# A change to a kernel

A Trainium2 kernel in raw Bass. Each change is traced through the code before it is run; then its result is given, and at the end why.

## The inputs

From the reference program:

~~~python
D_MODEL = 1024
BATCH = 1
SEQ = 256
DEPTH = 2
MEM_LEN = 256
RNN_WIDTH = D_MODEL
RNN_BLOCKS = 4
RNN_BLOCK = RNN_WIDTH // RNN_BLOCKS
CONV_WIDTH = 4
LRU_C = 8.0
HEAD_DIM = 64
N_Q_HEADS = D_MODEL // HEAD_DIM
N_KV_HEADS = 2
GROUP = N_Q_HEADS // N_KV_HEADS
ATTN_WIDTH = N_Q_HEADS * HEAD_DIM
KV_WIDTH = N_KV_HEADS * HEAD_DIM
WINDOW = 128
BLOCK = 128
ROPE_THETA = 500000.0
ROT_DIM = HEAD_DIM // 4
IN_COLS = 2 * RNN_WIDTH + ATTN_WIDTH + 2 * KV_WIDTH + 2 * D_MODEL
CROSS_HEADS = 4
CROSS_HEAD_DIM = D_MODEL // CROSS_HEADS
CROSS_WIDTH = CROSS_HEADS * CROSS_HEAD_DIM
D_FF = -(-8 * D_MODEL // (3 * 256)) * 256
LN_EPS = 1e-5
DEEPNORM_ALPHA = (2 * DEPTH) ** 0.25
DEEPNORM_BETA = (8 * DEPTH) ** -0.25
NEG_INF = -1e30
DEPTH_2 = 1
GRID_W = 64
CTX_LEN = 256
MIX_W = D_MODEL
NA_HEADS = 8
NA_HEAD_DIM = 64
NA_W = NA_HEADS * NA_HEAD_DIM
NA_KH = 8
NA_KW = 16
SGU_GROUPS = 8
SGU_W = MIX_W - NA_W
SGU_GROUP_DIM = SGU_W // SGU_GROUPS
SGU_CHUNK = 128
N_GROUPS = 4
def setup_inputs(seed=0):
    out = dict(first_inputs(seed))
    for name, value in second_inputs(seed + 1).items():
        if name != "x":
            out[name + "_2"] = value
    return out
def setup_inputs(seed=0):
    import zlib
    import numpy as np
    out = dict(_drawn_inputs(seed))
    spreads = {}
    factors = {'conv_b': 6.834,
     'b_rg': 42.13,
     'b_ig': 28.933,
     'sinks': 8.0,
     'q_gain_2': 8.0,
     'k_gain_2': 8.0,
     'rpb_2': 8.0,
     'sgu_ln_2': 200.0,
     'sgu_b_2': 200.0,
     'out_gain_2': 70.4,
     'rg_b_2': 200.0,
     're_b_2': 200.0,
     'rg_w_2': 5.676,
     're_w_2': 6.408,
     'w1_2': 4.788,
     'w3_2': 4.336,
     'w2_2': 4.396}
    for name, (base, spread) in spreads.items():
        noise = np.random.default_rng([zlib.crc32(name.encode()), seed]).standard_normal(out[name].shape)
        drawn = base * np.exp(spread * noise) if base else spread * noise
        out[name] = __import__('jax').numpy.asarray(drawn.astype(out[name].dtype))
    for name, factor in factors.items():
        out[name] = (out[name] * factor).astype(out[name].dtype)
    return out
~~~

## The kernel

This version passes the check below. Parts that the changes do not touch are left out, as marked.

~~~python
from contextlib import ExitStack
import numpy as np
import concourse.bass as bass
from concourse import mybir
F = mybir.dt.float32
R = mybir.dt.float32r
ALU = mybir.AluOpType
ACT = mybir.ActivationFunctionType
AX = mybir.AxisListType
S = 256
D = 1024
DEPTH = 2
# ... lines 13 to 17 left out
NEXP = 16
NFAR = NEXP - 2
# ... lines 20 to 27 left out
    def wide(name, l, col, rows=1024):
        for r in range(0, rows, 512):
            plan.append((name, l, r, 512, ((col, 512),)))
    def mlp(a, a2, b, l, n, split, beside=()):
# ... lines 32 to 81 left out
class Queue:
    def __init__(self, sem):
        self.sem, self.n, self.items, self.seen = sem, 0, [], {}
    def wait(self, tokens):
        for t in tokens:
            if t is None:
                continue
            if isinstance(t, list):
                self.wait(t)
                continue
            sem, value = t
            if self.seen.get(id(sem), 0) < value:
                self.seen[id(sem)] = value
                self.items.append(lambda e, sem=sem, value=value: e.wait_ge(sem, value))
    def put(self, fn, waits, inc=True):
        self.wait(waits)
        if inc:
            self.n += 1
            sem = self.sem
            self.items.append(lambda e: fn(e).then_inc(sem, 1))
            return (sem, self.n)
        self.items.append(fn)
        return None
    def last(self):
        return (self.sem, self.n)
def build(nc, ins, outs):
    ctx = ExitStack()
    with ctx:
        def sb(name, shape, dt=F):
            return ctx.enter_context(nc.sbuf_tensor(name, shape, dt))
        def sem(name):
            return ctx.enter_context(nc.semaphore(name))
        raw = sb("raw", [128, RAW, 2048])
        whs = sb("whs", [128, SPL, 2048], R)
        wls = sb("wls", [128, SPL, 2048], R)
        h = sb("h", [128, 2, D])
        P0 = [sb(f"P0{k}", [128, 8, S], R) for k in "hl"]
        P1 = [sb(f"P1{k}", [128, 8, S], R) for k in "hl"]
        memT = sb("memT", [128, 8, S])
        arena = sb("arena", [128, 6144])
        lnb = sb("lnb", [128, 2, D])
        ident = sb("ident", [128, 128])
        smask = sb("smask", [128, 256])
        rope = sb("rope", [128, 2, 2, 8])
        vec = sb("vec", [128, 2 * NVEC + 66])
        sink = sb("sink", [128, DEPTH, 16])
        sp8 = sb("sp8", [128, 2, 16])
        sm = sb("sm", [128, 704])
        mhalf = sb("mhalf", [128, 8])
        rw = sb("rw", [128, 8, 20])
        rwh = sb("rwh", [128, 8, 20], R)
        rwl = sb("rwl", [128, 8, 20], R)
        pos = sb("pos", [128, 2, 4])
        sel = sb("sel", [2, 128])
        row = sb("row", [2, 512])
        allone = sb("allone", [128, 128])
        flag = sb("flag", [128, 1], mybir.dt.int32)
        offi = sb("offi", [128, 16], mybir.dt.int32)
        tail_room = ctx.enter_context(ExitStack())
        tail = tail_room.enter_context(nc.sbuf_tensor("tail", [128, 10240 - 6144], F))
        end = tail_room.enter_context(nc.sbuf_tensor("end", [128, 16896 - 14336], F))
        mid_room = ctx.enter_context(ExitStack())
        mid = [mid_room.enter_context(nc.sbuf_tensor("mid", [128, 14336 - 10240], F))]
        banks = [ctx.enter_context(nc.psum_tensor(f"bank{i}", [128, 512], F)) for i in range(8)]
        PE, AC, VE, GP = (Queue(sem(n)) for n in ("s_pe", "s_act", "s_dve", "s_pool"))
        SP = Queue(None)
        s_raw = [sem(f"s_raw{i}") for i in range(RAW + 2)]
        s_out = sem("s_out")
        def arr(off, *shape):
            n = 1
            for x in shape:
                n *= x
            home, o = next((x, o) for x, o in ((end, 14336), (mid[0], 10240), (tail, 6144), (arena, 0)) if off >= o)
            v = home[:, off - o:off - o + n]
            if len(shape) == 2:
                v = v.rearrange("p (a b) -> p a b", a=shape[0])
            if len(shape) == 3:
                v = v.rearrange("p (a b c) -> p a b c", a=shape[0], b=shape[1])
            return v
        def mm(out, lhsT, rhs, start, stop, *w, inc=False, skip=False):
            return PE.put(lambda e: e.matmul(out, lhsT, rhs, start=start, stop=stop, skip_group_check=skip), w, inc)
        def tr(out, in_, *w, inc=False):
            n = in_.shape[0]
            return PE.put(lambda e: e.transpose(out, in_, ident[0:n, 0:n]), w, inc)
        def act(out, in_, func, *w, bias=0.0, scale=1.0, acc=None):
            if acc is None:
                return AC.put(lambda e: e.activation(out, in_, func, bias=bias, scale=scale), w)
            return AC.put(lambda e: e.activation(out, in_, func, bias=bias, scale=scale, accum_out=acc), w)
        def tt(out, a, b, op, *w):
            return VE.put(lambda e: e.tensor_tensor(out, a, b, op), w)
        def ts(out, a, s1, s2, op0, op1, *w):
            if s2 is None:
                return VE.put(lambda e: e.tensor_scalar(out, a, s1, None, op0), w)
            return VE.put(lambda e: e.tensor_scalar(out, a, s1, s2, op0, op1), w)
        def stt(out, a, s, b, op0, op1, *w):
            return VE.put(lambda e: e.scalar_tensor_tensor(out, a, s, b, op0, op1), w)
        def red(out, a, op, *w):
            return VE.put(lambda e: e.tensor_reduce(out, a, AX.X, op), w)
        def vcopy(out, a, *w):
            return VE.put(lambda e: e.tensor_copy(out, a), w)
        def recip(out, a, *w):
            return VE.put(lambda e: e.reciprocal(out, a), w)
        def gtt(out, a, b, op, *w):
            return GP.put(lambda e: e.tensor_tensor(out, a, b, op), w)
        def bcast(ap, n):
            return bass.AP(ap.tensor, ap.offset, [list(x) for x in ap.ap] + [[0, n]])
        def bcast_mid(ap, n):
            d = [list(x) for x in ap.ap]
            return bass.AP(ap.tensor, ap.offset, [d[0], [0, n]] + d[1:])
        def load(dst, src, *w, s=None):
            q = sem(s)
            SP.wait(w)
            SP.items.append(lambda e: e.dma_start(dst, src).then_inc(q, 16))
            return (q, 16)
        def rows_of(ap, n, off=0):
            return bass.AP(ap.tensor, off, [[0, 128], [1, n]])
        def now():
            return [VE.last(), AC.last(), PE.last(), GP.last()]
        def f32(ap):
            return ap.bitcast(F)
# ... lines 202 to 205 left out
        def split(pair, src, *w, free=None, mul=None):
            hi, lo = pair
            a = act(hi, src, ACT.Copy, list(w), free, scale=1.0 if mul is None else mul)
            if mul is None:
                return tt(lo, src, f32(hi), ALU.subtract, a)
            return stt(lo, src, mul, f32(hi), ALU.mult, ALU.subtract, a)
# ... lines 212 to 217 left out
        for n, u in enumerate(plan):
            if u[0] not in WHOLE and (u[0] != "w_ada_2" or n in summed):
                split_no[n] = len(order)
                order.append(n)
        slots = [(whs[:, i, :], wls[:, i, :]) for i in range(SPL)]
        slot_of = {}
        used = [None] * SPL
        until = {SPL: [u[0] for u in plan].index("w1_2")}
        raw_free = [None] * NU
        raws, raw_first = [raw[:, i, :] for i in range(RAW)], [None] * RAW
# ... lines 228 to 234 stand in the diff
        def raw_of(n):
            return raws[raw_slot[n][0]]
# ... lines 237 to 246 stand in the diff
                raw_count[i] += 1
                raw_slot[n] = (i, raw_count[i])
                SP.items.append(lambda e, n=n, i=i, to=raws[i]: e.dma_start(to, ins["ws"][n]).then_inc(s_raw[i], 16))
        def split_half():
            i = state["split"]
            if i >= len(order) or order[i] >= state["dma"]:
                return False
            n = order[i]
            f = state["half"]
            if n in summed:
                tok = modulate_half(n, f)
                state["half"] = 1 - f
                if f:
                    state["split"] += 1
                    raw_free[n] = tok
                    emit_dma()
                return True
            if n not in slot_of:
                ready_ = [j for j, x in enumerate(used) if n < until.get(j, NU) and (x is None or spl_free[x] is not None)]
                if not ready_:
                    return False
                j = min(ready_, key=lambda j: NU if used[j] is None else used[j])
                free = state["start"] if used[j] is None else spl_free[used[j]]
                used[j] = i
                slot_of[n] = (j, free)
            j, free = slot_of[n]
            c = slice(f * 1024, (f + 1) * 1024)
            tok = split([x[:, c] for x in slots[j]], raw_of(n)[:, c], here(n), free=free)
            state["half"] = 1 - f
            if f:
                state["split"] += 1
                split_tok[n] = [split_tok[n], tok]
                raw_free[n] = tok
                emit_dma()
            else:
                split_tok[n] = tok
# ... lines 283 to 286 left out
        def feed(k):
            for _ in range(k):
                split_half()
        def take(name, k):
            while state["take"] in summed:
                state["take"] += 1
            n = state["take"]
# ... lines 294 to 339 left out
        def to_fm(src, t, ks, dst, *w, free=None, scale=None, shift=None, mul=None, tb=(7, 6), tmp=None, off=0, k0=0, early=False):
            tok, todo = [], []
# ... lines 342 to 381 left out
        def gemm_tm(name, srcs, bank_of, evac, cols=512, by_src=False, units=None, keep=False, fine=False, mid=None):
# ... lines 383 to 386 left out
            for ui, i in ([(u, i) for i in range(len(srcs)) for u in range(last + 1)] if by_src else
                          [(u, i) for u in range(last + 1) for i in range(len(srcs))]):
                n, w, tok = units[ui]
# ... lines 390 to 425 left out
        def smv(off, n):
            return sm[:, off:off + n]
        L = {"lnb": None, "P1": None, "h": [[c_h[0]], [c_h[1]]]}
# ... lines 429 to 478 left out
        A = {"row": None}
# ... lines 480 to 485 left out
        def modulate_quarters(c, b):
            for ui in range(2):
                n, w, tok = take("w_ada_2", 4)
# ... lines 489 to 497 left out
        def norm_turn(l, which, rs, gb, dst, free, first, b, b2):
# ... lines 499 to 501 left out
            if first is None:
                first = norm_fm(l, which, 0, rs, dst, free, False)
# ... lines 504 to 508 left out
            second = norm_fm(l, which, 1, rs, dst, free, False)
# ... lines 510 to 567 left out
        A_GATE = 10240
# ... lines 569 to 591 left out
        def mem_setup():
            M = {}
            toks = []
            for t in range(2):
                tok, p = to_fm(ctm[:, t, :], t, range(8), memT, c_mem, tb=(5, 4))
# ... lines 597 to 599 left out
        def mixer(l, ready, phase):
# ... lines 601 to 605 left out
            C = {}
# ... lines 607 to 659 left out
            def gates(name, dst, vb, key):
                n, w, tok = take(name, 8)
# ... lines 662 to 678 left out
            def recurrence():
                for f in range(8):
                    a1 = act(tn[:, f, :], ra[:, f, :], ACT.Tanh, C["r"], phase, c_sp,
                             scale=sp8[:, 0, 8 * l + f:8 * l + f + 1])
                    a2 = act(ra[:, f, :], ra[:, f, :], ACT.Exp, a1, scale=sp8[:, 1, 8 * l + f:8 * l + f + 1])
                    if f % 2:
                        s_ = slice(f - 1, f + 1)
                        g1 = gtt(gi[:, s_, :], gi[:, s_, :], xc[:, s_, :], ALU.mult, C["i"], conv[f], conv[f - 1])
                        g2 = tt(xc[:, s_, :], ra[:, s_, :], ra[:, s_, :], ALU.mult, a2, g1, C["gpe"])
# ... lines 688 to 703 left out
            def gate_evac(which, c):
                def evac(t, bank, m):
                    C["sg"] = act(sg[:, which, t, c * 512:(c + 1) * 512], bank[:, :], ACT.Tanh, m, phase, C["rot"],
                                  scale=0.5)
# ... lines 708 to 720 left out
            def attention():
# ... lines 722 to 726 left out
                tok = []
# ... lines 728 to 871 left out
            free = L["P1"]
# ... lines 873 to 880 left out
        def cross(l, C, xt):
# ... lines 882 to 897 left out
            def attend():
                pt = {}
                ptfree = [None, None]
                def scores(t, hp):
# ... lines 902 to 917 left out
                    for j in range(2):
                        X[(t, hp)] = ts(Pb[:, o + j, :], Pb[:, o + j, :], den[:, o + j:o + j + 1], None, ALU.mult, None, v)
# ... lines 920 to 930 left out
                def weigh(hd):
# ... lines 932 to 940 left out
                    a = split(part(P1, slice(None), slice(2 * hd, 2 * hd + 2)), ps, m, free=L["P1"])
# ... lines 942 to 957 left out
            at = attend()
            next(at)
            side.append(at)
            finish_side()
            gb = load_ln(l, 2)
            rs = {}
            oT = [[X[("o", hd)] for hd in range(2)], [X[("o", hd)] for hd in range(2, 4)]]
            src = [(P1, t, oT) for t in range(2)]
# ... lines 966 to 971 stand in the diff
            return norm_turn(l, 2, rs, gb, P0, xfree, early[0], 0, 1)
        def mlp(nch, up, down, ready, gate, held=True):
            hb = arr(0, 4, 256)
            sb_ = arr(1024, 4, 256)
            start = now()
            done = {}
            def turn_hidden(c):
# ... lines 979 to 985 left out
                a = split(part(P1, slice(None), slice(2 * p, 2 * p + 2)),
                          banks[7][:, :].rearrange("p (a b) -> p a b", a=2), m, free=[start, done.get(("B", c - 2))])
                bankfree[7] = [a]
                done[("hT", c)] = a
            def up_chunk(c):
                units = [take(up, 4) for _ in range(2)]
                for ui, t in ((0, 0), (0, 1), (1, 0), (1, 1)):
                    b = 4 + (2 * c + t) % 3
                    n, w, tok = units[ui]
                    for kk in range(4):
                        k = ui * 4 + kk
                        m = mm3(banks[b][:, :], part(P0, slice(None), k, slice(t * 128, (t + 1) * 128)),
                                part(w, slice(None), kk), k == 0, k == 7, tok,
# ... lines 999 to 1007 left out
                    a = act(sb_[:, i, :], banks[b][:, 0:256], ACT.Silu, m, start, done.get(("hid", c - 2, t)))
                    if gate is None:
                        v = tt(hb[:, i, :], sb_[:, i, :], banks[b][:, 256:512], ALU.mult, a, done.get(("tr", c - 2)))
                    else:
                        v = stt(hb[:, i, :], sb_[:, i, :], gate(c, t), banks[b][:, 256:512], ALU.mult, ALU.mult,
                                a, done.get(("tr", c - 2)))
                    bankfree[b] = [v]
                    done[("hid", c, t)] = v
                    if t == 1:
                        if c == nch - 1 and held:
                            state["hold"] = True
                        release(n, m)
                    tick()
            def down_chunk(c):
# ... lines 1022 to 1024 left out
                n, w, tok = take(down, 2)
                for t in range(2):
                    for hf in range(2):
                        b = 2 * hf + t
                        for k in range(2):
                            m = mm3(banks[b][:, :], part(P1, slice(None), 2 * p + k, slice(t * 128, (t + 1) * 128)),
                                    part(w, slice(None), k, slice(hf * 512, (hf + 1) * 512)), c == 1 and k == 0,
                                    c == nch and k == 1, tok, done[("hT", c - 1)],
                                    bankfree[b] if c == 1 else None, inc=(k == 1))
                        done[("acc", t, hf)] = m
                    if t == 0 and c == nch - 1 and held:
                        turn_hidden(c)
                        feed(2)
                done[("B", c - 1)] = m
                release(n, m)
                if c == nch - 1 and held:
                    feed(2)
# ... lines 1042 to 1047 stand in the diff
            L["P1"] = PE.last()
            return done
        sq = arr(4096, D)
        ctxr = memT[:, :, :].rearrange("p a b -> p (a b)").rearrange("p (t d) -> p t d", t=2)
        cn = []
        cT = []
        ss, rs_ = smv(200, 8), smv(208, 8)
        Q = {"sq": None}
        def rms_rows(i, src, n, dst, *w):
            a = act(sq[:, 0:n], src, ACT.Square, list(w), Q["ph"], Q["sq"], acc=ss[:, i:i + 1])
            Q["sq"] = a
            v = ts(ss[:, i:i + 1], ss[:, i:i + 1], 1.0 / n, EPS, ALU.mult, ALU.add, a)
            g = gtt(rs_[:, i:i + 1], ss[:, i:i + 1], mhalf[:, 0:1], ALU.pow, v)
            return ts(dst, src, rs_[:, i:i + 1], None, ALU.mult, None, g, list(w), Q["ph"])
        hT = [to_fm(h[:, t, :], t, range(8), P0, c_h[t])[0] for t in range(2)]
        pump()
        c_sp = softplus_setup()
        c_rws = split((rwh[:, :, :], rwl[:, :, :]), rw[:, :, :], c_rw)
        for l in range(DEPTH):
            C, tok = mixer(l, hT, now())
            if l == DEPTH - 1:
                c_ctx = load(ctxr, ins["ctx"].rearrange("a (t p) d -> p (a t) d", p=128), C["attn_end"], s="d_ctx")
            tok = cross(l, C, tok)
            if l == DEPTH - 1:
                Q["ph"] = now()
                def ctx_rows():
                    for t in range(2):
                        cn.append(rms_rows(2 + t, ctxr[:, t, :], D, ctxr[:, t, :], c_ctx))
                        yield
                side.append(ctx_rows())
# ... lines 1078 to 1080 left out
                def ctx_fm():
                    yield
                    for t in range(2):
                        for g in range(2):
                            c_ctxfm.append(to_fm(ctxr[:, t, :], t, range(4 * g, 4 * g + 4), cT, cn[t], A["cols", 0],
                                                 scale=cols[:, 24:32], shift=cols[:, 16:24], tb=(7,),
                                                 free=C["attn_end"], tmp=arr(5120, 1024))[0])
                            yield
                            yield
                side.append(ctx_fm())
            gb = load_ln(l, 3)
            A["start", l] = now()
            done = mlp(NFC, "ffn_wi", "ffn_wo", tok, None)
            rs = {}
            N = {}
            if l < DEPTH - 1:
                ln_all(rs, done)
                hT = norm_turn(l, 3, rs, gb, P0, PE.last(), None, 4, 5)
        ph = [L["P1"], c_ctxfm[-1], PE.last()]
        slots.append(tuple(p[:, :, :].rearrange("p a b -> p (a b)") for p in P1))
        used.append(None)
        state["start"] = [L["P1"]]
        gab = lnb
        rb = smv(400, 20)
        c_rb = [load(smv(400, 4), rows_of(ins["rg_b"], 4), C["attn_end"], s="d_rb0"),
                load(smv(404, 16), rows_of(ins["re_b"], 16), C["attn_end"], s="d_rb1")]
        xs = arr(0, 2, D)
# ... lines 1108 to 1118 left out
        feed(1)
        for t in range(2):
            v = ts(ss[:, t:t + 1], ss[:, t:t + 1], 1.0 / D, EPS, ALU.mult, ALU.add, R_[t])
            R_[t] = gtt(rs_[:, t:t + 1], ss[:, t:t + 1], mhalf[:, 0:1], ALU.pow, v)
        feed(1)
        for t in range(2):
            xn.append(ts(xs[:, t, :], h[:, t, :], rs_[:, t:t + 1], None, ALU.mult, None, R_[t], ph))
        c_gab = [load(gab[:, i, :], rows_of(ins["b_ada"], D, o), L["lnb"], s=f"d_gab{i}")
                 for i, o in enumerate((2048, 5120))]
        feed(2)
        kT, vt, qT = arr(6144, 4, 512), arr(8192, 4, 512), arr(5120, 4, 256)
        sqb = arr(4096, 512)
# ... lines 1131 to 1133 left out
        ub, vb = arr(14336, 2, 512), arr(15872, 2, 512)
        Z = {}
        def rms_heads(i, bank, m, dst, gain, kcol):
            ps = bank[:, :].rearrange("p (a b) -> p a b", a=8)
            a = act(sqb, bank[:, :], ACT.Square, m, ph, Z.get("sq", Q["sq"]))
            s8, r8 = smv(216 + 8 * (i % 2), 8), smv(232 + 8 * (i % 2), 8)
            v = red(s8, sqb.rearrange("p (a b) -> p a b", a=8), ALU.add, a)
# ... lines 1141 to 1160 left out
        def x_fm():
            for t in range(2):
                xT[t] += to_fm(xs[:, t, :], t, range(8), P0, xn[t], scale=cols[:, 8:16], shift=cols[:, 0:8],
                               free=ph, tb=(5, 4), tmp=arr(5120, 1024))[0]
# ... lines 1165 to 1208 left out
        def attention2():
            ex, pt = {}, {}
            sfree, ptfree = [None] * 4, [None] * 3
            items = [(t, hd) for t in range(2) for hd in range(8)]
# ... lines 1213 to 1300 left out
        def gate_u(t):
            m, free = Z["um", t]
# ... lines 1303 to 1352 left out
        for c in range(2):
            state["slow"] = c == 1
            if c == 0:
                cst = arr(2048, 384)
                c_cst = load(cst, ins["cst"], Q["ph"], s="d_cst")
# ... lines 1358 to 1360 left out
        for t in range(2):
            fT.append(to_fm(xs[:, t, :], t, range(8), P0, xn_[t], scale=cols[:, 40:48], shift=cols[:, 32:40],
                            free=[yfree, A["cols", 1]], tmp=arr(A_GATE, 1024))[0])
# ... lines 1364 to 1370 left out
        rows = [p[:, :, :].rearrange("p a b -> p (a b)").rearrange("p (t d) -> p t d", t=2) for p in P1]
# ... lines 1372 to 1382 left out
        gate = smv(424, 32)
# ... lines 1384 to 1403 left out
        v = tt(t16, lg[:, :, 4:20].rearrange("p a (b c) -> p a b c", b=4), bcast(oh, 4), ALU.mult, v)
        for g in range(4):
            v = vcopy(w4, t16[:, :, 0, :], v) if g == 0 else tt(w4, w4, t16[:, :, g, :], ALU.add, v)
        v = red(s1, w4, ALU.max, v)
        inv = smv(550, 2)
        v = softmax4(e4, w4, inv, v)
        v = tt(e4, e4, bcast(inv, 4), ALU.mult, v)
        v = first_max(o1, e4, v)
        v = stt(w4, o1, -2.0, e4, ALU.mult, ALU.add, v)
        v = first_max(o2, w4, v)
        v = tt(o1, o1, o2, ALU.add, v)
        def spread(dst, e_, v):
            p0 = list(e_.ap[0])
            a = bass.AP(e_.tensor, e_.offset, [p0, [4, 2], [0, 4], [1, 4]])
            b = bass.AP(oh.tensor, oh.offset, [p0, [4, 2], [1, 4], [0, 4]])
            return tt(dst.rearrange("p (t g e) -> p t g e", t=2, g=4), a, b, ALU.mult, v)
        mask, slot, cmax, gs = smv(336, 32), smv(368, 32), smv(552, 1), smv(304, 16)
        vm = spread(mask, o1, v)
        v = tt(o1, o1, e4, ALU.mult, vm)
        v = red(s1, o1, ALU.add, v)
        v = recip(s2, s1, v)
        v = tt(s2, s2, ptop, ALU.mult, v)
        v = tt(o1, o1, bcast(s2, 4), ALU.mult, v)
        v_gate = spread(gate, o1, v)
        state["slow"] = False
        tri, ones, iota = cst[:, 0:128], cst[:, 128:256], cst[:, 256:384]
        for dst, pairs in ((0, ((tri, 0),)), (1, ((ones, 0), (tri, 1))), (2, ((ones, 0), (ones, 1)))):
            for j, (a, t) in enumerate(pairs):
                m = mm(banks[4][:, 16 * dst:16 * dst + 16], a, mask[:, 16 * t:16 * t + 16], j == 0, j == len(pairs) - 1,
                       vm, c_cst, bankfree[4], inc=(j == len(pairs) - 1))
        v = stt(slot, banks[4][:, 0:32], 1.0, mask, ALU.add, ALU.mult, m)
        v1_ = red(cmax, banks[4][:, 32:48], ALU.max, m)
        bankfree[4] = [v, v1_]
        cnt, ends, begins, place = smv(96, 16), smv(112, 16), smv(128, 16), smv(144, 32)
        first, second = smv(176, 2), smv(178, 2)
        c_ = vcopy(cnt, banks[4][:, 32:48], m)
        bankfree[4] = [v, v1_, c_]
        d_ = VE.put(lambda e: e.tensor_tensor_scan(ends, ones[:, 0:16], cnt, 0.0, ALU.mult, ALU.add), [c_, c_cst])
        d_ = tt(begins, ends, cnt, ALU.subtract, d_)
        v_off = vcopy(offi[:, :], begins, d_)
        v_flag = ts(flag[:, :], cmax, 128.0, None, ALU.is_le, None, v1_)
        place3 = place.rearrange("p (t e) -> p t e", t=2)
        d_ = tt(place3, mask.rearrange("p (t e) -> p t e", t=2), bcast_mid(begins, 2), ALU.mult, v_off)
        d_ = tt(place, place, slot, ALU.add, d_, v)
        a_ = red(first, place3, ALU.max, d_)
        d_ = red(second, place3, ALU.add, d_)
        v_place = tt(second, second, first, ALU.subtract, a_, d_)
        v_slot = ts(slot, slot, -1.0, None, ALU.add, None, v, v_place)
        def finish(done, T={}):
            fo = [arr(4096 + 512 * i, 512) for i in range(4)]
            for t in range(2):
                for n in range(2):
                    s_ = slice(n * 512, (n + 1) * 512)
                    o = fo[2 * n + t]
                    v = tt(o, banks[2 * n + t][:, :], gab[:, 1, s_], ALU.mult, done[("acc", t, n)], A["rows", 1])
                    v = tt(h[:, t, s_], h[:, t, s_], o, ALU.add, v, T.get(("h", t)))
                SP.wait([v])
                SP.items.append(lambda e, t=t: e.dma_start(outs[0][0, t * 128:(t + 1) * 128, :], h[:, t, :])
                                .then_inc(s_out, 16))
            SP.wait([c_sel])
            SP.items.append(lambda e: e.wait_ge(s_out, 32))
        mid_room.close()
        tail_room.close()
        Pm = sb("Pm", [128, 2, 128], R)
        Pall = sb("Pall", [128, 2, 512], R)
# ... lines 1469 to 1474 stand in the diff
        landing = sb("landing", [128, 2, 2048])
        start = now()
        Back = sb("Back", [128, 2, 256], R)
        def sparse():
            hb, sb_ = arr(0, 2, 256), arr(1024, 2, 256)
            T, done = {}, {}
            xall = [arr(2432, 5, 640), memT[:, :, :].rearrange("p a b -> p (a b)")[:, 0:1920].rearrange("p (a b) -> p a b", a=3)]
            count = arr(5632, 512)
            parts = ((0, 0, 5), (1, 5, 8))
            def g_(*key):
                return T.get(key)
            def onehot(e):
                for t in range(2):
                    T["P", e] = ts(Pm[:, t, :], iota, slot[:, 16 * t + e:16 * t + e + 1], None, ALU.is_equal, None,
                                   v_slot, c_cst, start, g_("PT", e - 1))
            def gather():
                z = [GP.put(lambda e, x=x: e.memset(x[:, :, 512:640], 0.0), [start]) for x in xall]
                for j in range(4):
                    n_ = ts(count[:, j * 128:(j + 1) * 128], iota, float(128 * j + 1), None, ALU.add, None, c_cst, start)
                for t in range(2):
                    p_ = ts(Pall[:, t, :], count, first[:, t:t + 1], None, ALU.is_equal, None, n_, v_place, start)
                    p_ = stt(Pall[:, t, :], count, second[:, t:t + 1], f32(Pall[:, t, :]), ALU.is_equal, ALU.add, p_)
                for k in range(8):
                    for i in range(4):
                        t, p = i // 2, i % 2
                        m = mm(banks[k][:, :], rows[p][:, t, k * 128:(k + 1) * 128], Pall[:, t, :], i == 0, i == 3,
# ... lines 1501 to 1504 left out
                    T["all", k] = v
                T["zero"], T["rows"] = z, m
# ... lines 1507 to 1510 left out
            def begin(q, e):
                q.items.append(lambda g: begin_at.__setitem__(
                    (id(q), e), g.value_load(offi[0:1, e:e + 1], min_val=0, max_val=512)))
            def pick(e):
                begin(AC, e)
                begin(VE, e)
                for i, k0, k1 in parts:
                    hi, lo = part(x_of(e), slice(None), slice(k0, k1))
                    def place_of(q, i=i):
                        return xall[i][:, :, bass.ds(begin_at[id(q), e], 128)]
                    a = AC.put(lambda g, hi=hi, at=place_of: g.activation(hi, at(AC), ACT.Copy, bias=0.0, scale=1.0),
                               [[T["all", k] for k in range(k0, k1)], T["zero"], p0_free, T["rows"], g_("up", e - 2)])
                    v = VE.put(lambda g, hi=hi, lo=lo, at=place_of: g.tensor_tensor(lo, at(VE), f32(hi), ALU.subtract),
                               [a, T["zero"], [T["all", k] for k in range(k0, k1)], g_("up", e - 2)])
                    T["x", e, i] = v
# ... lines 1526 to 1532 stand in the diff
                a = red(both[:, 0:2], at3, ALU.max, v)
                v = red(both[:, 2:4], at3, ALU.add, v)
                v = stt(both[:, 2:4], both[:, 2:4], float(NEXP - 2), both[:, 0:2], ALU.add, ALU.subtract, v, a)
                g = tt(hit3, at3, bcast(both[:, 0:2], 16), ALU.is_equal, v)
                g = tt(hit, hit, gate, ALU.mult, g, v_gate)
                g1 = red(share[:, 0:2], hit3, ALU.add, g)
                g2 = red(share[:, 2:4], gate3, ALU.add, v_gate)
# ... lines 1540 to 1565 stand in the diff
            def turn_onehot(e):
                for t in range(2):
                    tr(banks[7][:, 256 + t * 128:384 + t * 128], f32(Pm[:, t, :]), T["P", e], bankfree[7])
                for t in range(2):
                    m = mm(banks[7][:, 0:1], f32(Pm[:, t, :]), gate[:, 16 * t + e:16 * t + e + 1], t == 0, t == 1,
                           v_gate, inc=(t == 1))
                T["PT", e] = m
                a = act(back(e % 2), banks[7][:, 256:512].rearrange("p (a b) -> p a b", a=2), ACT.Copy, m, start)
                T["B", e] = a
                a = act(gs[:, e:e + 1], banks[7][:, 0:1], ACT.Copy, m)
                T["gs", e] = a
                bankfree[7] = [a]
            def up(c):
                e, i, b = c // 2, c % 2, (4, 5, 0)[c % 3]
                for ui, (n, w, tok) in enumerate([take("w1_2", 4) for _ in range(2)]):
                    for kk in range(4):
                        k = 4 * ui + kk
                        m = mm3(banks[b][:, :], part(x_of(e), slice(None), k), part(w, slice(None), kk),
# ... lines 1584 to 1593 stand in the diff
                if e < NFAR:
                    v = tt(hb[:, i, :], sb_[:, i, :], banks[b][:, 256:512], ALU.mult, w)
                else:
                    v = stt(hb[:, i, :], sb_[:, i, :], gs[:, e:e + 1], banks[b][:, 256:512], ALU.mult, ALU.mult, w,
                            T["gs", e])
                bankfree[b] = [v]
                T["hid", c] = v
                release(n, m)
                feed(1)
            def turn_hidden(c):
                i = c % 2
                for k in range(2):
                    m = tr(banks[7][:, k * 128:(k + 1) * 128], hb[:, i, k * 128:(k + 1) * 128], T["hid", c],
                           bankfree[7], inc=(k == 1))
                T["tr", c] = m
                v = split(part(hid, slice(None), slice(2 * i, 2 * i + 2)),
                          banks[7][:, 0:256].rearrange("p (a b) -> p a b", a=2), m, free=[T["rows"], g_("dn", c - 2)])
                bankfree[7] = [v]
                T["hT", c] = v
            def down(c):
                e, i = c // 2, c % 2
                n, w, tok = take("w2_2", 2)
                for hf in range(2):
                    b = ((6, 4) if e == NEXP - 1 else (3, 6) if e % 2 else (2, 1))[hf]
                    cols_ = slice(hf * 512, (hf + 1) * 512)
                    for k in range(2):
                        m = mm3(banks[b][:, :], part(hid, slice(None), 2 * i + k),
                                part(w, slice(None), k, cols_), i == 0 and k == 0, i == 1 and k == 1, tok,
                                T["hT", c], bankfree[b] if i == 0 and k == 0 else None, inc=(k == 1))
                    if i and e < NFAR:
                        v = act(Y[e % 2][:, cols_], banks[b][:, :], ACT.Copy, m, start, g_("wr", e - 2))
                    elif i:
                        v = split(part(Yp, slice(None), cols_), banks[b][:, :], m, free=[start, g_("sc", e - 1)])
                    if i:
                        bankfree[b] = [v]
                        T["y", e, hf] = v
                T["dn", c] = m
                release(n, m)
                if i and e < NFAR:
                    write(e)
            def scatter(e):
                for hf in range(2):
                    for t in range(2):
                        b = 2 * hf + t
                        for p in range(2):
                            m = mm(banks[b][:, :], back(e % 2)[:, t, :], Yp[p][:, hf * 512:(hf + 1) * 512],
                                   e == NFAR and p == 0, e == NEXP - 1 and p == 1, T["y", e, hf], T["B", e],
                                   bankfree[b] if e == NFAR else None, inc=(p == 1))
                        done[("acc", t, hf)] = m
                T["sc", e] = m
            raws.extend(landing[:, i, :] for i in range(2))
# ... lines 1645 to 1650 stand in the diff
            used[SPL], state["start"] = None, T["rows"]
            pick(0)
            feed(4)
            pick(1)
            state["slow"] = True
            feed(2)
            for c in range(2 * NEXP):
                e = c // 2
                up(c)
                if c == 2:
                    places()
                if c == 2 * NFAR - 4:
                    onehot(NFAR)
                if c == 2 * NFAR - 2:
                    turn_onehot(NFAR)
# ... lines 1666 to 1676 stand in the diff
                feed(1)
                if c == 2 * NFAR:
                    fetch()
            turn_hidden(2 * NEXP - 1)
            scatter(NFAR)
            down(2 * NEXP - 1)
            scatter(NEXP - 1)
            finish(done, T)
        def dense():
            finish(mlp(2 * NEXP, "w1_2", "w2_2", fT, lambda c, t: gate[:, 16 * t + c // 2:16 * t + c // 2 + 1],
                       held=False))
        engines = (SP, AC, VE, PE, GP)
        for q in engines:
            q.wait([v_flag])
        saved = [(q.n, dict(q.seen), q.items) for q in engines]
        kept = (dict(state), list(raw_free), list(spl_free), dict(split_tok), [list(b) for b in bankfree],
                list(used), dict(slot_of), list(raw_used), list(raw_count), dict(raw_slot))
        ways = []
        for way in (sparse, dense):
            for q, (n, seen, _) in zip(engines, saved):
                q.n, q.seen, q.items = n, dict(seen), []
# ... lines 1698 to 1705 left out
            raw_used[:], raw_count[:] = kept[7], kept[8]
# ... lines 1707 to 1711 left out
            assert state["take"] == NU
            ways.append([q.items for q in engines])
        for q, (_, _, items) in zip(engines, saved):
            q.items = items
        def run(e, i):
            for f in engines[i].items:
# ... lines 1718 to 1747 left out
    for i, (name, l, r, rows, runs) in enumerate(plan):
# ... lines 1749 to 1793 left out
def kernel(**inputs):
# ... lines 1795 to 1799 left out
    for name, a in _layout(inputs).items():
        a = np.ascontiguousarray(a)
        arrays[f"in_{name}_dram"] = a
        ins[name] = nc.dram_tensor(f"in_{name}_dram", a.shape, _mybir.dt.from_np(a.dtype), kind="ExternalInput").ap()
# ... lines 1804 to 1807 left out
~~~

## The check

Each version is built for the chip and then run in the instruction-level simulator with its race detector on. The run must end, and the outputs must be finite and agree with the reference within bounds. A version can fail by a data race, a semaphore race, a deadlock, NaN or inf, wrong values, a read of memory that it has not written, or a refusal by the build. The simulator fills memory that was never written with NaN and refuses most reads of bytes that still belong to an earlier tile.

## Change 1, to the kernel above

~~~diff
--- before.py
+++ after.py
@@ -228,7 +228,7 @@
         raw_used, raw_count, raw_slot = [None] * RAW, [0] * RAW, {}
         spl_free = [None] * len(order)
         split_tok = {}
-        state = {"start": None, "half": 0, "slow": False, "dma": 0, "split": 0, "take": 0, "pace": 1, "n": 0, "hold": False}
+        state = {"start": None, "half": 0, "slow": False, "dma": 0, "split": 0, "take": 0, "pace": 1, "n": 0, "hold": False, "loose": False}
         def here(n):
             i, count = raw_slot[n]
             return (s_raw[i], 16 * count)
@@ -237,10 +237,11 @@
         def emit_dma():
             while state["dma"] < NU:
                 n = state["dma"]
+                age = [-1 if x is None else x for x in raw_used]
                 free = [i for i, x in enumerate(raw_used) if x is None or raw_free[x] is not None]
-                if not free:
+                if not free or not (state["loose"] or min(age) == min(age[i] for i in free)):
                     return
-                i = min(free, key=lambda i: -1 if raw_used[i] is None else raw_used[i])
+                i = min(free, key=lambda i: age[i])
                 state["dma"] += 1
                 SP.wait([raw_first[i] if raw_used[i] is None else raw_free[raw_used[i]]])
                 raw_used[i] = n
@@ -966,6 +967,7 @@
             gemm_tm("co_w", src, lambda i: i, res_evac(rs, 0))
             state["hold"] = True
             early = []
+            state["loose"] = True
             gemm_tm("co_w", src, lambda i: 2 + i, res_evac(rs, 1), by_src=True,
                     mid=lambda: early.append(norm_fm(l, 2, 0, rs, P0, xfree, True)))
             L["P1"] = PE.last()
@@ -1042,6 +1044,8 @@
                 tick()
             for c in range(nch):
                 up_chunk(c)
+                if held and c:
+                    state["loose"] = False
                 if c:
                     down_chunk(c)
             down_chunk(nch)
@@ -1469,6 +1473,7 @@
         Y = [sb(f"Y{i}", [128, 1024]) for i in range(2)]
         Yp = [sb(f"Yp{k}", [128, 1024], R) for k in "hl"]
         yd = nc.dram_tensor("ydram", (NFAR * 128, 1024), F).ap()
+        toi = sb("toi", [128, 16], mybir.dt.int32)
         idx = [sb(f"idx{i}", [128, 1], mybir.dt.int32) for i in range(4)]
         s_y = [sem(f"s_y{i}") for i in range(2)]
         s_g = [sem(f"s_g{i}") for i in range(4)]
@@ -1526,7 +1531,7 @@
             def places():
                 at, hit = smv(144, 32), smv(456, 32)
                 at3, hit3, gate3 = (x.rearrange("p (t e) -> p t e", t=2) for x in (at, hit, gate))
-                base, both, valid = smv(96, 16), smv(660, 4), smv(668, 4)
+                base, both, valid = smv(176, 16), smv(660, 4), smv(668, 4)
                 v = ts(base, iota[:, 0:16], 128.0, None, ALU.mult, None, v_slot, c_cst)
                 v = tt(at3, mask.rearrange("p (t e) -> p t e", t=2), bcast_mid(base, 2), ALU.mult, v)
                 v = tt(at, at, slot, ALU.add, v)
@@ -1540,26 +1545,37 @@
                 g = tt(share[:, 2:4], share[:, 2:4], share[:, 0:2], ALU.subtract, g1, g2)
                 v = ts(valid, both, float(128 * NFAR), None, ALU.is_lt, None, v)
                 T["share"] = tt(share, share, valid, ALU.mult, g, v)
-                v = tt(both, both, valid, ALU.mult, v)
+                v = ts(valid, valid, -1e6, 1e6, ALU.mult, ALU.add, T["share"])
+                v = tt(both, both, valid, ALU.add, v)
                 for i in range(4):
                     T["idx", i] = vcopy(idx[i][:, :], both[:, i:i + 1], v)
+                p = red(smv(672, 1), tri, ALU.add, c_cst)
+                p = ts(smv(672, 1), smv(672, 1), -1.0, 127.0, ALU.mult, ALU.add, p)
+                v = ts(hit[:, 0:16], cnt, smv(672, 1), None, ALU.is_le, None, p, g)
+                v = ts(hit[:, 0:16], hit[:, 0:16], 1e6, smv(672, 1), ALU.mult, ALU.add, v)
+                v = tt(hit[:, 0:16], hit[:, 0:16], base, ALU.add, v)
+                T["to"] = vcopy(toi[:, :], hit[:, 0:16], v)
             share = smv(664, 4)
             far = [arr(2432 + 1024 * i, 1024) for i in range(3)] + [memT[:, 0:4, :].rearrange("p a b -> p (a b)")]
             def write(e):
-                GP.wait([T["y", e, 0], T["y", e, 1]])
-                GP.items.append(lambda g: g.dma_start(yd[e * 128:(e + 1) * 128, :], Y[e % 2][:, :]).then_inc(s_y[e % 2], 16))
+                GP.wait([T["y", e, 0], T["y", e, 1], T["to"]])
+                GP.items.append(lambda g: g.indirect_dma_start(
+                    yd[:, :], bass.IndirectOffsetOnAxis(ap=toi[:, e:e + 1], axis=0), Y[e % 2][:, :], None,
+                    bounds_check=NFAR * 128 - 1, oob_is_err=False).then_inc(s_y[e % 2], 16))
                 T["wr", e] = (s_y[e % 2], 16 * (e // 2 + 1))
             def fetch():
+                z = [GP.put(lambda e, x=x: e.memset(x, 0.0), [T["x", NEXP - 1, 0], T["x", NEXP - 1, 1]]) for x in far]
                 for i in (0, 2, 1, 3):
-                    GP.wait([T["wr", NFAR - 1], T["wr", NFAR - 2], T["idx", i], T["x", NEXP - 1, 0], T["x", NEXP - 1, 1]])
+                    GP.wait([T["wr", NFAR - 1], T["wr", NFAR - 2], T["idx", i], z])
                     GP.items.append(lambda g, i=i: g.indirect_dma_start(
-                        far[i], None, yd[:, :], bass.IndirectOffsetOnAxis(ap=idx[i][:, :], axis=0)).then_inc(s_g[i], 16))
+                        far[i], None, yd[:, :], bass.IndirectOffsetOnAxis(ap=idx[i][:, :], axis=0),
+                        bounds_check=NFAR * 128 - 1, oob_is_err=False).then_inc(s_g[i], 16))
             def combine(t):
                 a, b = far[t], far[2 + t]
-                v = ts(a, a, share[:, t:t + 1], None, ALU.mult, None, (s_g[t], 16), T["share"])
+                v = act(a, a, ACT.Identity, (s_g[t], 16), T["share"], scale=share[:, t:t + 1])
                 v = stt(b, b, share[:, 2 + t:3 + t], a, ALU.mult, ALU.add, (s_g[2 + t], 16), v)
-                v = tt(b, b, gab[:, 1, :], ALU.mult, v, A["rows", 1])
-                T["h", t] = tt(h[:, t, :], h[:, t, :], b, ALU.add, v)
+                v = gtt(b, b, gab[:, 1, :], ALU.mult, v, A["rows", 1])
+                T["h", t] = gtt(h[:, t, :], h[:, t, :], b, ALU.add, v)
             def back(b):
                 return Back[:, b, :].rearrange("p (a b) -> p a b", a=2)
             hid = [Pall[:, p, :].rearrange("p (a b) -> p a b", a=4) for p in range(2)]
@@ -1584,10 +1600,9 @@
                                 k == 0, k == 7, tok, T["x", e, ui], bankfree[b] if k == 0 else None, inc=(kk == 3))
                     if ui == 0:
                         release(n, m)
-                        feed(1)
                         if c:
                             turn_hidden(c - 1)
-                        feed(1)
+                        feed(2)
                 T["up", e] = m
                 a = act(sb_[:, i, :], banks[b][:, 0:256], ACT.Silu, m, start, g_("hid", c - 2))
                 w = [a, g_("tr", c - 2)]
@@ -1645,6 +1660,7 @@
             raw_first.extend([start] * 2)
             raw_used.extend([None] * 2)
             raw_count.extend([0] * 2)
+            state["loose"] = True
             emit_dma()
             gather()
             until.clear()
@@ -1666,11 +1682,11 @@
                     onehot(NFAR + 1)
                 if c == 2 * NFAR:
                     turn_onehot(NFAR + 1)
-                if c >= 2 * NEXP - 2:
-                    combine(c % 2)
                 feed(1)
                 if c:
                     down(c - 1)
+                if c >= 2 * NEXP - 2:
+                    combine(c % 2)
                 feed(1)
                 if c % 2 == 0 and 2 <= e + 1 < NEXP:
                     pick(e + 1)
~~~

### Trace

1. Hunks in order.
- `state` gains `"loose": False`.
- `emit_dma` picks a raw slot by `age`. Unless loose, it returns when the oldest slot is not free.
- `cross` sets loose True before the second `co_w` product. `mlp` sets it False when `held and c`.
- New tile `toi` [128,16] int32.
- `places`: `base` moves from sm 96..111 to 176..191. Invalid indices become at least 1e6. sm column 672, `hit[:, 0:16]` and `toi` are built.
- `write` becomes an indirect scatter into `yd`, indexed by `toi[:, e:e+1]`, on `s_y[e%2]`.
- `fetch` zeroes `far` on Pool, then gathers with a bounds check on `s_g[i]`.
- `combine` puts its first scale on ScalarE and its last two operations on Pool.
- `up` moves one `feed(1)` behind `turn_hidden`.
- Sparse sets loose True before `emit_dma()`. `combine` moves behind `down(c - 1)`.

2. Raw ring. Can the strict rule reuse a slot too early? The chosen i still comes from `free`, and `SP.wait([raw_first[i] if raw_used[i] is None else raw_free[raw_used[i]]])` is kept. `here(n)` still returns `16 * count` for that slot. A slot's second DMA is issued only behind the token that consumed the first, so no two increments of one `s_raw[i]` overlap. For unused slots age is -1 and both minima are -1, so the first fill proceeds.

3. Can strict mode stall the build? Suppose the oldest slot holds unit m. Emission stops until `raw_free[m]` is set, while the younger slots still hold the units after m. `split_half` walks `order` in plan order, so a split unit m is reached first. A whole unit depends on `release`, whose body is left out, as are RAW and the rest of `take`. Nothing printed takes more than two units ahead of a release. On the queues, every wait names a token already made when it is appended, so the issued graph has no cycle. `kept` copies `dict(state)`, so the new key is saved for the dense way; the restoring lines are left out.

4. `base` at 176..191 covers `first` (176..177) and `second` (178..179). Is either still wanted? Their last readers are the `Pall` operations in `gather()`, issued before the loop, while `places()` comes at c = 2. Between them VectorE runs `T["x", e, i]`, which waits ScalarE copies that wait `T["all", k]`, the evacuated gather products. Those products need the finished `Pall`. `places` itself reads 144..175, and 176..179 only as the new `base`, never as `first` or `second`. The overlap is ordered and the old values are dead.

5. Was the move needed? `cnt` is sm 96..111 and the new code reads it after `base` is written; at the old place it would have held multiples of 128. At 176 it does not. `ss` starts at 200, clear of 191. Column 672 follows `valid` 668..671 and fits within 704.

6. Value of column 672. `slot` is (product+1)*mask and later loses 1, and `onehot` compares it with `iota`. So tri[k,m] is 1 for k < m. A row sum at partition k is 127-k, and `-1.0, 127.0` gives k: partition 0 gives 0, 64 gives 64, 127 gives 127. The contents of `cst` are left out, but the slot arithmetic fixes this reading. `cst` occupies 2048..2431; the sparse `hb`, `sb_` and `xall` take 0..511, 1024..1535 and 2432 up, so tri is intact.

7. `toi`. `cnt <= p` marks unused rows, then *1e6 + p, then + base. For cnt = 20 in expert 3, partition 5 gives 389 and partition 20 gives 1000404. All are exact in fp32. Bound NFAR*128-1 = 1791: 389 passes and 1000404 is skipped. Expert 13's last row is 13*128+127 = 1791, inside. `hit` is reused after `g`, which waited `g1`, the last reader of `hit3`. Each step waits its predecessor, as required, since the Trainium skill's VectorE page says the pipeline drain does not make a same-engine read-after-write safe. One immediate with one pointer scalar is an ordinary operand pair.

8. Index side. `valid` is overwritten only behind `T["share"]`, its last reader as 0/1. It becomes 0 or 1e6, then `both` is added. A valid index is 128e + slot with slot < cnt[e], exactly a scattered row, so no unwritten `yd` row is gathered.

9. Is `T["to"]` set before `write(0)`? `write(0)` is in `down(1)`, at c = 2, and `places()` precedes `down(c - 1)` in that trip. `toi` sits in space freed from earlier tiles; its writer follows VectorE work that waited `start = now()`. Its 64 bytes a partition cannot be totalled because RAW and SPL are left out.

10. Scatter against scatter. Are write(e) and write(e+1) ordered? `T["y", e+1]` waits `g_("wr", e - 1)` only, so both may be in flight. Their rows are 128e..128e+cnt-1 and 128(e+1).., disjoint, and indices within one DMA are distinct. The DMA page's warning on repeated scatter indices is therefore met. The declared destination is all of `yd[:, :]`; a detector taking that instead of the touched rows would report a race. The Trainium skill does not say, so it stays a risk. Y reuse is guarded by `g_("wr", e - 2)`, so increments on one `s_y` do not overlap.

11. Gather. `wr` 13 is (s_y[1],112) and `wr` 12 is (s_y[0],112), covering all 14 writes. The memsets wait `T["x",15,*]`, the last readers of `xall`; `pick(15)` is issued at c = 28 just before `fetch()`. Each gather waits `z`, so the zeroes land first and skipped rows hold 0, not old data. Share there is also 0.

12. `combine`. At c = 30 and 31 ScalarE waits `(s_g[t],16)` and `T["share"]`. A [128,1] scale is legal on ScalarE. VectorE waits that and `s_g[2+t]`; Pool waits VectorE and itself. All operands are SBUF, so Pool is allowed. `h` on Pool follows that VectorE token, hence earlier VectorE users; `finish` waits `T["h", t]` before touching `h`. The move behind `down` leaves it before both final `scatter` calls and `finish`.

13. `up`. `turn_hidden(c - 1)` earlier or later than a feed changes only queue order; bank 7 still goes through `bankfree[7]`, and its `hid` write keeps `g_("dn", c - 2)`.

14. Weighing: no printed line gives a certain failure. The riskiest access is the pair of overlapping scatters into `yd`, closed by `tt(hit[:, 0:16], hit[:, 0:16], base, ...)`, which keeps their rows apart. Next is the strict ring with `release` unseen. The forecast is a pass.

Verdict before the run: it passes the check (chance of passing: 77 in 100).

### Result

The version failed with a data race.

~~~text
RaceCondition: Single-core race (core 0)
WRITE(arena) without proper synchronization with prior op READ(arena) which is Pool instruction #71, but this WRITE is only synchronized with Pool instructions through #65.
Prior Instruction I-8572 :  PL TensorTensor wait:S[s_pool]>=47 out=[dt.float32@h_set:[[2048, 128], [1, 1024]]] in=[dt.float32@h_set:[[2048, 128], [1, 1024]], dt.float32@arena_set+4480:[[6144, 128], [1, 1024]]] op=AluOpType.add  update:S[s_pool]++1
Current Instruction I-7742 : DVE TensorTensor wait:S[s_pe]>=906 out=[dt.float32@arena_set+4096:[[6144, 128], [1, 512]]] in=[dt.float32@bank0_set:[[512, 128], [1, 512]], dt.float32@lnb_set+1024:[[2048, 128], [1, 512]]] op=AluOpType.mult  update:S[s_dve]++1
~~~

## Trying a fix

The prior instruction I-8572, Pool #71, is the last addition of `combine(0)`: it has `h` at offset 0 and reads `far[2]`, 1024 columns from arena 4480. The current one, I-7742, is the VectorE product in `finish` for t = 0, n = 0, which writes `fo[0]`, arena 4096..4607. They share 4480..4607. While that addition ran on VectorE, the product's wait on `done` covered it, since the last `scatter` on PE had itself waited a later VectorE step, the split into `Yp`. The change makes it `gtt`, yet the product still waits only `done` and `A["rows", 1]`; it is ordered behind Pool #65, not #71. `T["h", t]` is awaited one line later, after the write. The repair tried here puts that token on the product. `fo[1]` and `fo[2]` also meet 4480..5503; the wait for t = 0 precedes both. `far[3]` is in `memT`, and `far[1]` is last read on VectorE ahead of the split into `Yp` that the last `scatter` waited for, so the wait on `done` covers it and neither needs another token.

~~~diff
--- before.py
+++ after.py
@@ -1460,5 +1460,6 @@
                     s_ = slice(n * 512, (n + 1) * 512)
                     o = fo[2 * n + t]
-                    v = tt(o, banks[2 * n + t][:, :], gab[:, 1, s_], ALU.mult, done[("acc", t, n)], A["rows", 1])
+                    v = tt(o, banks[2 * n + t][:, :], gab[:, 1, s_], ALU.mult, done[("acc", t, n)], A["rows", 1],
+                           T.get(("h", t)))
                     v = tt(h[:, t, s_], h[:, t, s_], o, ALU.add, v, T.get(("h", t)))
                 SP.wait([v])
~~~

The first product of `finish` now waits the Pool addition of `combine(0)`, so all three overlapping `fo` tiles are written after `far[2]` is read. The token exists before `finish` is built, and Pool never waits for `finish`, so no cycle arises. In the dense way `T` is empty and the wait is None. No space is added. The remaining risk is a second race hidden by this one, such as the whole-tensor `yd` scatters; the message comes from late code, which makes that less likely. Chance of passing: 88 in 100.

The patched version passed the check.

The run confirms the missing wait: with it on the product in `finish`, the check passes; the patched version was not run on a chip. The patch cures the fault and keeps all of the change. It gives up the overlap of each row tile's first product with the Pool addition. For t = 1 that is more order than needed, since `T["h", 1]` reads `far[3]` in `memT`.

## Why change 1 failed

The deciding rule is in the message and the Trainium skill's architecture page: engines run independently unless a semaphore orders them. A write must therefore be ordered behind the last read of its bytes on another engine. Before the change both the read and the write were on VectorE, and the product's wait on `done` covered the read, since the last `scatter` on PE had waited a later VectorE step, the split into `Yp`.

A chip has the same unordered pair, so a late Pool add could put wrong values into `h`.

The trace in hindsight. Step 12 went wrong. It said "`finish` waits `T["h", t]` before touching `h`", which is true, and stopped there. The write to `o` stands one line above that wait, and the address of `o` was never compared with `far`. That `combine` is issued ahead of `finish`, as the step notes, does not order this pair, because the Pool and VectorE queues are separate. The printed offsets showed the overlap before the run.

Step 14's "no printed line gives a certain failure" is therefore false. Its riskiest access, the pair of scatters into `yd`, is not named by the message, and the patched version passes with those scatters unchanged.

To carry over. When an operation moves from one engine to another, find the next writer of every buffer it reads, and the next reader and writer of every buffer it writes, comparing addresses rather than names. Check that each is ordered behind the moved operation, by its own wait, by an earlier wait in its queue or by a chain of waits; a wait on the instruction after it is too late.
